# Splitting the remainder computation of the feed-forward output panels between GpSimd and VectorE

A Trainium2 kernel in raw Bass, reviewed for correctness before it was run.

## The reference

~~~python
import math
import jax, jax.numpy as jnp
from jax import lax
import numpy as np
D_MODEL = 1024
BATCH = 1
SEQ = 512
DEPTH = 2
DEC_BATCH = 8
DEC_SEQ = 8
PAST_LEN = 2048
PAGE_SIZE = 128
N_MIXERS = 2
N_MLA_LAYERS = (DEPTH + 1) // 2
N_MLSTM_LAYERS = DEPTH // 2
MLA_HEADS = 16
MLA_NOPE = 64
MLA_ROPE = 32
MLA_V = 64
Q_RANK = 384
KV_RANK = 256
MLA_IN = Q_RANK + KV_RANK + MLA_ROPE
MLA_SCALE = (MLA_NOPE + MLA_ROPE) ** -0.5
ROPE_BASE = 10000.0
Q_BLOCK = 128
MLSTM_HEADS = 4
MLSTM_DK = 128
MLSTM_DV = 256
MLSTM_QK = MLSTM_HEADS * MLSTM_DK
MLSTM_HV = MLSTM_HEADS * MLSTM_DV
MLSTM_IN = 2 * MLSTM_QK + 2 * MLSTM_HV + 2 * MLSTM_HEADS
MLSTM_CHUNK = 64
GATE_CAP = 15.0
D_FF = 2816
PLE_DIM = 256
NORM_EPS = 1e-6
kernel_name = 'hybrid_mla_mlstm_macaron_step'
def rmsnorm(x, g):
    x32 = x.astype(jnp.float32)
    y = x32 * lax.rsqrt(jnp.mean(x32 * x32, axis=-1, keepdims=True) + NORM_EPS)
    return (y * g.astype(jnp.float32)).astype(x.dtype)
def swiglu(h, w_in, w_out):
    a, b = jnp.split(h @ w_in, 2, axis=-1)
    return (jax.nn.silu(a) * b) @ w_out
def rope(x, pos):
    half = x.shape[-1] // 2
    inv = ROPE_BASE ** (-jnp.arange(half, dtype=jnp.float32) / half)
    ang = pos.astype(jnp.float32)[:, None] * inv[None, :]
    cos = jnp.cos(ang)[:, None, :]
    sin = jnp.sin(ang)[:, None, :]
    x32 = x.astype(jnp.float32)
    x1, x2 = x32[..., :half], x32[..., half:]
    return jnp.concatenate([x1 * cos - x2 * sin, x1 * sin + x2 * cos], axis=-1).astype(x.dtype)
def mla_project(h, pos, w_in, g_q, g_kv, w_uq):
    z = h @ w_in
    cq = rmsnorm(z[..., :Q_RANK], g_q)
    ckv = rmsnorm(z[..., Q_RANK:Q_RANK + KV_RANK], g_kv)
    kr = rope(z[..., Q_RANK + KV_RANK:][:, :, None, :], pos)[:, :, 0, :]
    q = jnp.einsum('btr,rhd->bthd', cq, w_uq)
    q_nope = q[..., :MLA_NOPE]
    q_rope = rope(q[..., MLA_NOPE:], pos)
    return q_nope, q_rope, ckv, kr
def latent_attend(q_nope, q_rope, ckv, kr, q_pos, k_pos, w_uk):
    q_abs = jnp.einsum('...qhd,rhd->...qhr', q_nope, w_uk)
    s = jnp.einsum('...qhr,...kr->...hqk', q_abs, ckv) + jnp.einsum('...qhd,...kd->...hqk', q_rope, kr)
    s = s.astype(jnp.float32) * MLA_SCALE
    s = jnp.where(k_pos[None, :] <= q_pos[:, None], s, -jnp.inf)
    p = jax.nn.softmax(s, axis=-1).astype(ckv.dtype)
    return jnp.einsum('...hqk,...kr->...qhr', p, ckv)
def mla_attend_prompt(q_nope, q_rope, ckv, kr, w_uk):
    b, t = q_nope.shape[0], q_nope.shape[1]
    qb = math.gcd(Q_BLOCK, t)
    nb = t // qb
    pos = jnp.arange(t)
    def blocks(a):
        return jnp.moveaxis(a.reshape((b, nb, qb) + a.shape[2:]), 1, 0)
    def one(args):
        qn, qr, qp = args
        return latent_attend(qn, qr, ckv, kr, qp, pos, w_uk)
    o = lax.map(one, (blocks(q_nope), blocks(q_rope), pos.reshape(nb, qb)))
    return jnp.moveaxis(o, 0, 1).reshape(b, t, MLA_HEADS, KV_RANK)
def mla_attend_sample(q_nope, q_rope, ckv_new, kr_new, cache_ckv, cache_krope, layer, page_table, w_uk):
    past = page_table.shape[1] * cache_ckv.shape[2]
    t = q_nope.shape[1]
    q_pos = past + jnp.arange(t)
    k_pos = jnp.arange(past + t)
    def one(args):
        pt, qn, qr, cn, kn = args
        ck = cache_ckv[layer, pt].reshape(past, KV_RANK).astype(cn.dtype)
        kk = cache_krope[layer, pt].reshape(past, MLA_ROPE).astype(kn.dtype)
        ck = jnp.concatenate([ck, cn], axis=0)
        kk = jnp.concatenate([kk, kn], axis=0)
        return latent_attend(qn, qr, ck, kk, q_pos, k_pos, w_uk)
    return lax.map(one, (page_table, q_nope, q_rope, ckv_new, kr_new))
def mla_output(o_lat, w_uv, w_out):
    b, t = o_lat.shape[0], o_lat.shape[1]
    v = jnp.einsum('bthr,rhv->bthv', o_lat, w_uv).reshape(b, t, MLA_HEADS * MLA_V)
    return v @ w_out
def mlstm_chunkwise(q, k, v, ig, lf, C0, n0, m0):
    b, t = q.shape[0], q.shape[1]
    L = math.gcd(MLSTM_CHUNK, t)
    nc = t // L
    def chunks(a):
        a = jnp.swapaxes(a, 1, 2)
        a = a.reshape(a.shape[:2] + (nc, L) + a.shape[3:])
        return jnp.moveaxis(a, 2, 0)
    causal = jnp.tril(jnp.ones((L, L), dtype=bool))
    def step(carry, inp):
        C, n, m = carry
        qc, kc, vc, ic, fc = inp
        bcum = jnp.cumsum(fc, axis=-1)
        logD = ic[..., None, :] + bcum[..., :, None] - bcum[..., None, :]
        logD = jnp.where(causal, logD, -jnp.inf)
        m_t = jnp.maximum(bcum + m[..., None], jnp.max(logD, axis=-1))
        decay = jnp.exp(bcum + m[..., None] - m_t)
        S = jnp.einsum('bhtd,bhsd->bhts', qc, kc) * jnp.exp(logD - m_t[..., None])
        num = jnp.einsum('bhts,bhsv->bhtv', S, vc) + decay[..., None] * jnp.einsum('bhtd,bhdv->bhtv', qc, C)
        den = jnp.sum(S, axis=-1) + decay * jnp.einsum('bhtd,bhd->bht', qc, n)
        h = num / jnp.maximum(jnp.abs(den), jnp.exp(-m_t))[..., None]
        m_new = m_t[..., -1]
        w_s = jnp.exp(ic + bcum[..., -1:] - bcum - m_new[..., None])
        carry_decay = jnp.exp(bcum[..., -1] + m - m_new)
        C_new = carry_decay[..., None, None] * C + jnp.einsum('bhs,bhsd,bhsv->bhdv', w_s, kc, vc)
        n_new = carry_decay[..., None] * n + jnp.einsum('bhs,bhsd->bhd', w_s, kc)
        return (C_new, n_new, m_new), h
    (C, n, m), hs = lax.scan(step, (C0, n0, m0), (chunks(q), chunks(k), chunks(v), chunks(ig), chunks(lf)))
    hs = jnp.moveaxis(hs, 0, 2).reshape(b, MLSTM_HEADS, t, MLSTM_DV)
    return jnp.swapaxes(hs, 1, 2), (C, n, m)
def softcap(x):
    return GATE_CAP * jnp.tanh(x / GATE_CAP)
def mlstm_mixer(h, C0, n0, m0, w_in, b_i, b_f, g_head, w_out):
    b, t = h.shape[0], h.shape[1]
    z = h @ w_in
    cuts = [MLSTM_QK, 2 * MLSTM_QK, 2 * MLSTM_QK + MLSTM_HV, 2 * MLSTM_QK + 2 * MLSTM_HV,
            2 * MLSTM_QK + 2 * MLSTM_HV + MLSTM_HEADS]
    q, k, v, o, ig, fg = jnp.split(z.astype(jnp.float32), cuts, axis=-1)
    q = q.reshape(b, t, MLSTM_HEADS, MLSTM_DK) * (MLSTM_DK ** -0.5)
    k = k.reshape(b, t, MLSTM_HEADS, MLSTM_DK)
    v = v.reshape(b, t, MLSTM_HEADS, MLSTM_DV)
    ig = softcap(ig + b_i.astype(jnp.float32))
    lf = jax.nn.log_sigmoid(softcap(fg + b_f.astype(jnp.float32)))
    hh, state = mlstm_chunkwise(q, k, v, ig, lf, C0.astype(jnp.float32), n0.astype(jnp.float32),
                                m0.astype(jnp.float32))
    hh = hh * lax.rsqrt(jnp.mean(hh * hh, axis=-1, keepdims=True) + NORM_EPS)
    hh = hh.reshape(b, t, MLSTM_HV) * g_head.astype(jnp.float32)
    out = (jax.nn.sigmoid(o) * hh).astype(h.dtype)
    return out @ w_out, state
def setup_inputs(seed: int = 0) -> dict:
    key = jax.random.key(seed)
    keys = list(jax.random.split(key, 40))
    def nrm(shape, scale=1.0):
        return jax.random.normal(keys.pop(), shape, jnp.float32) * scale
    def gain(shape):
        return 1.0 + nrm(shape, 0.02)
    n_pages = PAST_LEN // PAGE_SIZE
    n_pool = (5 * DEC_BATCH * n_pages) // 4
    page_table = jax.random.permutation(keys.pop(), n_pool)[:DEC_BATCH * n_pages]
    page_table = page_table.reshape(DEC_BATCH, n_pages).astype(jnp.int32)
    nA, nB = N_MLA_LAYERS, N_MLSTM_LAYERS
    return {
        'x_prompt': nrm((BATCH, SEQ, D_MODEL)),
        'x_sample': nrm((DEC_BATCH, DEC_SEQ, D_MODEL)),
        'cache_ckv': nrm((nA, n_pool, PAGE_SIZE, KV_RANK)),
        'cache_krope': nrm((nA, n_pool, PAGE_SIZE, MLA_ROPE)),
        'state_C': nrm((nB, DEC_BATCH, MLSTM_HEADS, MLSTM_DK, MLSTM_DV), MLSTM_DK ** -0.5),
        'state_n': nrm((nB, DEC_BATCH, MLSTM_HEADS, MLSTM_DK)),
        'state_m': nrm((nB, DEC_BATCH, MLSTM_HEADS)),
        'page_table': page_table,
        'p_prompt': nrm((DEPTH, BATCH, SEQ, PLE_DIM)),
        'p_sample': nrm((DEPTH, DEC_BATCH, DEC_SEQ, PLE_DIM)),
        'g_ffa': gain((DEPTH, D_MODEL)),
        'w_ffa_in': nrm((DEPTH, D_MODEL, 2 * D_FF), D_MODEL ** -0.5),
        'w_ffa_out': nrm((DEPTH, D_FF, D_MODEL), D_FF ** -0.5),
        'g_mix': gain((DEPTH, D_MODEL)),
        'g_ffb': gain((DEPTH, D_MODEL)),
        'w_ffb_in': nrm((DEPTH, D_MODEL, 2 * D_FF), D_MODEL ** -0.5),
        'w_ffb_out': nrm((DEPTH, D_FF, D_MODEL), D_FF ** -0.5),
        'g_ple': gain((DEPTH, D_MODEL)),
        'w_ple_gate': nrm((DEPTH, D_MODEL, D_MODEL), D_MODEL ** -0.5),
        'w_ple_proj': nrm((DEPTH, PLE_DIM, D_MODEL), PLE_DIM ** -0.5),
        'w_mla_in': nrm((nA, D_MODEL, MLA_IN), D_MODEL ** -0.5),
        'g_q_lat': gain((nA, Q_RANK)),
        'g_kv_lat': gain((nA, KV_RANK)),
        'w_uq': nrm((nA, Q_RANK, MLA_HEADS, MLA_NOPE + MLA_ROPE), Q_RANK ** -0.5),
        'w_uk': nrm((nA, KV_RANK, MLA_HEADS, MLA_NOPE), KV_RANK ** -0.5),
        'w_uv': nrm((nA, KV_RANK, MLA_HEADS, MLA_V), KV_RANK ** -0.5),
        'w_mla_out': nrm((nA, MLA_HEADS * MLA_V, D_MODEL), (MLA_HEADS * MLA_V) ** -0.5),
        'w_mlstm_in': nrm((nB, D_MODEL, MLSTM_IN), D_MODEL ** -0.5),
        'b_igate': nrm((nB, MLSTM_HEADS), 0.1),
        'b_fgate': jnp.linspace(3.0, 6.0, MLSTM_HEADS, dtype=jnp.float32)[None, :] + nrm((nB, MLSTM_HEADS), 0.1),
        'g_mlstm_head': gain((nB, MLSTM_HV)),
        'w_mlstm_out': nrm((nB, MLSTM_HV, D_MODEL), MLSTM_HV ** -0.5),
        'g_final': gain((D_MODEL,)),
    }
def reference(x_prompt, x_sample, cache_ckv, cache_krope, state_C, state_n, state_m, page_table,
              p_prompt, p_sample, g_ffa, w_ffa_in, w_ffa_out, g_mix, g_ffb, w_ffb_in, w_ffb_out,
              g_ple, w_ple_gate, w_ple_proj, w_mla_in, g_q_lat, g_kv_lat, w_uq, w_uk, w_uv, w_mla_out,
              w_mlstm_in, b_igate, b_fgate, g_mlstm_head, w_mlstm_out, g_final):
    seq = x_prompt.shape[1]
    dec_seq = x_sample.shape[1]
    past = page_table.shape[1] * cache_ckv.shape[2]
    positions = (jnp.arange(seq), past + jnp.arange(dec_seq))
    xs = [x_prompt, x_sample]
    ps = (p_prompt, p_sample)
    ckv_out, kr_out = ([], []), ([], [])
    C_out, n_out, m_out = ([], []), ([], []), ([], [])
    for i in range(DEPTH):
        j = i // N_MIXERS
        for g in range(2):
            x = xs[g]
            pos = positions[g]
            x = x + 0.5 * swiglu(rmsnorm(x, g_ffa[i]), w_ffa_in[i], w_ffa_out[i])
            h = rmsnorm(x, g_mix[i])
            if i % N_MIXERS == 0:
                q_nope, q_rope, ckv, kr = mla_project(h, pos, w_mla_in[j], g_q_lat[j], g_kv_lat[j], w_uq[j])
                if g == 0:
                    o_lat = mla_attend_prompt(q_nope, q_rope, ckv, kr, w_uk[j])
                else:
                    o_lat = mla_attend_sample(q_nope, q_rope, ckv, kr, cache_ckv, cache_krope, j,
                                              page_table, w_uk[j])
                mix = mla_output(o_lat, w_uv[j], w_mla_out[j])
                ckv_out[g].append(ckv)
                kr_out[g].append(kr)
            else:
                if g == 0:
                    nb = x.shape[0]
                    C0 = jnp.zeros((nb, MLSTM_HEADS, MLSTM_DK, MLSTM_DV), jnp.float32)
                    n0 = jnp.zeros((nb, MLSTM_HEADS, MLSTM_DK), jnp.float32)
                    m0 = jnp.zeros((nb, MLSTM_HEADS), jnp.float32)
                else:
                    C0, n0, m0 = state_C[j], state_n[j], state_m[j]
                mix, (C, n, m) = mlstm_mixer(h, C0, n0, m0, w_mlstm_in[j], b_igate[j], b_fgate[j],
                                             g_mlstm_head[j], w_mlstm_out[j])
                C_out[g].append(C)
                n_out[g].append(n)
                m_out[g].append(m)
            x = x + mix
            x = x + 0.5 * swiglu(rmsnorm(x, g_ffb[i]), w_ffb_in[i], w_ffb_out[i])
            gate = jax.nn.sigmoid(rmsnorm(x, g_ple[i]) @ w_ple_gate[i])
            x = x + gate * (ps[g][i] @ w_ple_proj[i])
            xs[g] = x
    y_prompt = rmsnorm(xs[0], g_final)
    y_sample = rmsnorm(xs[1], g_final)
    return (y_prompt, y_sample,
            jnp.stack(ckv_out[0]), jnp.stack(kr_out[0]), jnp.stack(ckv_out[1]), jnp.stack(kr_out[1]),
            jnp.stack(C_out[0]), jnp.stack(n_out[0]), jnp.stack(m_out[0]),
            jnp.stack(C_out[1]), jnp.stack(n_out[1]), jnp.stack(m_out[1]))
_drawn_inputs = setup_inputs
def setup_inputs(seed=0):
    import zlib
    import numpy as np
    out = dict(_drawn_inputs(seed))
    spreads = {}
    factors = {'g_ffa': 3.191,
     'g_ffb': 4.44,
     'g_ple': 8.0,
     'g_q_lat': 8.0,
     'g_kv_lat': 3.039,
     'g_mlstm_head': 7.4,
     'g_final': 2.873}
    for name, (base, spread) in spreads.items():
        noise = np.random.default_rng([zlib.crc32(name.encode()), seed]).standard_normal(out[name].shape)
        drawn = base * np.exp(spread * noise) if base else spread * noise
        out[name] = __import__('jax').numpy.asarray(drawn.astype(out[name].dtype))
    for name, factor in factors.items():
        out[name] = (out[name] * factor).astype(out[name].dtype)
    return out
~~~

## The kernel before

This version passed the check below.

Parts that the change does not touch are left out, as marked.

~~~python
from contextlib import ExitStack
import numpy as np
import concourse.bass as bass
from concourse import mybir
ACT = mybir.ActivationFunctionType
ALU = mybir.AluOpType
AX = mybir.AxisListType
F32 = mybir.dt.float32
F32R = mybir.dt.float32r
BF16 = mybir.dt.bfloat16
P = 128
D = 1024
NC_D = D // P
FF = 2816
NC_F = FF // P
TP, TS = 512, 64
T = TP + TS
TA = 320
SPANS = (slice(0, TA), slice(TA, T))
NB, TB = 8, 8
NTT = 5
EPS = 1e-6
NH, NOPE, ROPE, VD = 16, 64, 32, 64
QR, KR = 384, 256
PAGE, NPG = 128, 16
SCALE = (NOPE + ROPE) ** -0.5
LH, DK, DV = 4, 128, 256
CAP = 15.0
PD = 256
UNIT = 112
RAW, SPLIT = 4, 2
NEG = -1e30
PARTS = [(0, 6), (6, 14), (14, 22)]
HT = T // 2
HALVES = (slice(0, HT), slice(HT, T))
GAINS = ["ffa0", "mix0", "ffb0", "ple0", "ffa1", "mix1", "ffb1", "ple1", "final", "head"]
GCOL = {n: i * NC_D for i, n in enumerate(GAINS)}
GCOL["q"], GCOL["kv"] = 80, 83
NG = 85
C_ID, C_ONE, C_ROPE, C_BLK, C_SEL, C_TRI, C_STRI = 0, 128, 136, 712, 720, 1232, 1360
NCF = 1424
B_ID, B_CAUSAL, B_SAMPLE = 0, 128, 256
NCB = 768
STAGES = [("embed", 8, 8)]
# ... lines 45 to 54 left out
NPANEL = _p
FFNS = ["ffa0", "ffb0", "ffa1", "ffb1"]
# ... lines 57 to 89 left out
PART = [[Part(f, q) for q in range(3)] for f in range(4)]
# ... lines 91 to 99 left out
def hybrid_step(nc, ins, outs):
    I = ins
    with ExitStack() as ctx:
        def sem(name):
            return ctx.enter_context(nc.semaphore(name))
# ... lines 105 to 119 left out
        TAIL = whole.end - 4 * NB * NPG - 32
# ... lines 121 to 132 left out
        XTL = whole.at
        xTl = whole.put("xTl", [P, 4, 3, HT], F32R)
        xTf = Region(nc, XTL, whole.at).put("xTf", [P, 4, 3, HT])
        GR = whole.at
        g2h = whole.put("g2h", [P, 2, 8, P], F32R)
        g3h = whole.put("g3h", [P, 2, 8, P], F32R)
        GL = whole.at
# ... lines 140 to 146 left out
        TMP = whole.at
# ... lines 148 to 174 left out
        ps = nc.psum_tensor("ps", [P, 8, 512], F32)
# ... lines 176 to 206 left out
        NORMS = ["ffa0", "mix0", "ffb0", "ple0", "ffa1", "mix1", "ffb1", "ple1", "final"]
        XG = {n: 8 * i for i, n in enumerate(["mix0", "ple0", "mix1", "ple1"])}
        SQ = {n: 8 * i for i, n in enumerate(NORMS[1:8])}
        AC = {n: 8 * i + (5 if i > 1 else 0) for i, n in enumerate(NORMS)}
# ... lines 211 to 220 left out
        QA = mu.put("QA", [P, 3, NB * TB * NH])
# ... lines 222 to 226 left out
        Q = mu1.put("Q", [P, 2, T])
        mu2 = Region(nc, X0, X1)
        KEYS = NPG * PAGE + TS
        S = mu2.put("S", [P, 2, KEYS])
        KTh = mu2.put("KTh", [P, 2, 2, 512], F32R)
        KTl = mu2.put("KTl", [P, 2, 2, 512], F32R)
        KR_ = mu2.put("KR_", [P, 512])
# ... lines 234 to 236 left out
        PP = mxx.put("PP", [P, 2, 1280])
        PT = mxx.put("PT", [P, 2, 1280])
        Vp = mxx.put("Vp", [P, 4, P])
        Kp = mxx.put("Kp", [P, 2, TP])
        WT = mxx.put("WT", [P, 2, KR])
# ... lines 242 to 254 left out
        QT = [0, P, 3 * P, 6 * P]
        KO = [0, 4 * P, 7 * P, 9 * P]
# ... lines 257 to 276 left out
        PM, PH, PO = P0["mla_in"], P0["mla_heads"], P0["mla_out"]
# ... lines 278 to 483 left out
        def mla_dves(dve, v, link, rms, added):
# ... lines 485 to 491 left out
            for k in range(6):
# ... lines 493 to 496 left out
                if k != 2:
                    link(dve.tensor_tensor(sq[:, :], z, z, ALU.mult))
                    if k > 2:
                        dve.wait_ge(cqh_act, k - 2)
                        dve.scalar_tensor_tensor(out=cql[:, k - 3, :], in0=z, scalar=gqs[:, k - 3:k - 2],
                                                 in1=cqh[:, k - 3, :].bitcast(F32), op0=ALU.mult,
                                                 op1=ALU.subtract).then_inc(cq_ready, 1)
                    dve.tensor_tensor(acc[:, 0:T], acc[:, 0:T], sq[:, :], ALU.add).then_inc(acc_done, 1)
                    dve.wait_ge(acc_done, a0 + k + (1 if k < 2 else 0))
# ... lines 506 to 553 left out
            def output_lower(p):
                dve.wait_ge(ov_hi, p + 1)
                dve.tensor_tensor(oTl[:, p, 0:TP], ps[:, pv_bank, :], oTh[:, p, 0:TP].bitcast(F32), ALU.subtract).then_inc(ov_lo, 1)
            rope_query(0)
            for p in range(NH // 2):
# ... lines 559 to 582 left out
            def kt_copy(n):
                for c in (0, 1):
                    dve.wait_ge(kt_act, 2 * n + c + 1)
                    dve.tensor_tensor(KTl[:, n % 2, c, :], ps[:, 4 + c, :], KTh[:, n % 2, c, :].bitcast(F32),
                                      ALU.subtract).then_inc(kt_dve, 1)
            def query_lower(b):
                dve.wait_ge(qs_hi, b + 1)
                dve.tensor_tensor(QAl[:, :, :], QA[:, 0:2, b * P:(b + 1) * P], QAh[:, :, :].bitcast(F32),
                                  ALU.subtract).then_inc(qs_lo, 1)
            def rope_copy(b):
                dve.wait_ge(krp_t, b + 1)
# ... lines 594 to 653 left out
            for q in (0, 1):
                for s in (0, 1):
# ... lines 656 to 658 left out
                    dve.tensor_tensor(oTl[rows, 4 * q:4 * q + 4, TP:T], src,
                                      oTh[rows, 4 * q:4 * q + 4, TP:T].bitcast(F32), ALU.subtract).then_inc(sv_lo, 1)
            added("mla_out", 1)
        pt_banks, pv_bank = [(7, 5, 6), (4, 2, 3)], 6
# ... lines 663 to 667 left out
        def mla_pes(pe, v, products, sums, tiles, xgh, xgl):
# ... lines 669 to 873 left out
            for b in range(NB):
# ... lines 875 to 879 left out
                for g in range(4):
# ... lines 881 to 883 left out
                    if b and g == 3:
                        probs_t(b - 1, 4)
                        out_s(b - 1, 3)
                    elif b:
                        out_s(b - 1, g)
                        probs_t(b - 1, g + 1)
# ... lines 890 to 935 left out
        QDW = TS + TB
# ... lines 937 to 942 left out
        SD = (SDa, SDb)
# ... lines 944 to 951 left out
        RB = lt.put("RB", [P, T])
        lt2 = Region(nc, lt.at, whole.end)
        RA, RC, RD = (lt.put(n, [P, T]) for n in ("RA", "RC", "RD"))
        RE = lt.put("RE", [P, 2 * TS + NB])
# ... lines 956 to 960 left out
        SO = [0, 4 * P, 7 * P, 9 * P, 10 * P]
        GP, IP, LO = P0["mlstm_gates"], P0["mlstm_in"], P0["mlstm_out"]
        GT, IT, LT = T0["mlstm_gates"], T0["mlstm_in"], T0["mlstm_out"]
        OP = IP + 16
# ... lines 965 to 977 left out
        def mlstm_loads(sp, load):
            w = I["w_mlstm_in"][0].rearrange("(c p) n -> p c n", p=P)
            G = 2 * LH * DK + 2 * LH * DV
# ... lines 981 to 1014 left out
        def mlstm_lowers(pool, lower, stage):
# ... lines 1016 to 1020 left out
            for h in range(LH):
# ... lines 1022 to 1027 left out
                for c in (2 * h, 2 * h + 1):
                    pool.wait_ge(l_hi, c + 1)
                    pool.tensor_tensor(gTl[:, c, :], so[:, c, :], gTh[:, c, :].bitcast(F32),
                                       ALU.subtract).then_inc(l_lo, 1)
            for k in range(2, 8):
                lower(LO + k, 0, 8)
# ... lines 1034 to 1036 left out
        def mlstm_acts(act, upper, root, added, norm):
            upper(GP + 1, 0, 8)
            root(norm, D); norm += 1
            with nc.allow_non_contiguous_dma(reason="biases and stabilisers, a word each"):
                act.dma_start(bg[0:LH, 0:1], I["b_igate"].rearrange("a h -> h a")).then_inc(st_ready, 16)
                act.dma_start(bg[0:LH, 1:2], I["b_fgate"].rearrange("a h -> h a")).then_inc(st_ready, 16)
# ... lines 1043 to 1109 left out
        def mlstm_dves(dve, v, link, rms, added):
# ... lines 1111 to 1118 left out
            L = slice(0, LH)
# ... lines 1120 to 1148 left out
            for t in range(16):
# ... lines 1150 to 1154 left out
                if t == 1:
                    dve.wait_ge(g_act, 3)
                    link(dve.tensor_scalar(RD[L, :], RD[L, :], 1.0, None, ALU.subtract))
                    link(dve.reciprocal(RD[L, :], RD[L, :]))
                if t == 2:
# ... lines 1160 to 1163 left out
                if t == 3:
                    link(dve.scalar_tensor_tensor(out=RA[L, :], in0=RA[L, :], scalar=CAP, in1=RC[L, :],
                                                  op0=ALU.mult, op1=ALU.subtract))
                    link(dve.tensor_tensor_scan(RB[L, :], m_add[L, :], RA[L, :], 0.0, ALU.add, ALU.max))
                    mb = m0[0:LH, :].rearrange("h (b a) -> h b a", a=1).to_broadcast([LH, NB, TB])
# ... lines 1169 to 1171 left out
                    link(dve.tensor_copy(RE[L, 0:TS].rearrange("h (b t) -> h b t", t=TB), end.to_broadcast([LH, NB, TB])))
                    link(dve.tensor_tensor(RE[L, TS:2 * TS].rearrange("h (b t) -> h b t", t=TB), mb, segs(RB), ALU.subtract))
                    dve.tensor_tensor(RE[L, 2 * TS:2 * TS + NB].rearrange("h (b a) -> h b a", a=1),
                                      m0[0:LH, :].rearrange("h (b a) -> h b a", a=1), end, ALU.subtract).then_inc(g_dve, 1)
                if t >= 5:
                    by_tokens(t - 5)
                if t == 6:
# ... lines 1179 to 1187 left out
                    link(dve.tensor_tensor(wC[:, 0:16].rearrange("p (s h) -> p s h", h=LH),
                                           cols[:, 0:16].rearrange("p (s h) -> p s h", h=LH), mt_, ALU.subtract))
                    dve.tensor_tensor(wC[0:TS, 16:20], cols[0:TS, 16:20], cols[0:TS, 40:44], ALU.subtract).then_inc(wc_in, 1)
                if t == 12:
                    dve.wait_ge(wc_ex, 2)
# ... lines 1193 to 1297 left out
        def mlstm_pes(pe, v, products, sums, tiles, xgh, xgl):
# ... lines 1299 to 1356 left out
            def numerators(h, j):
                pe.wait_ge(l_SD, NTT * h + j + 1)
                if j >= 2:
                    pe.wait_ge(l_nu, 5 * h + j - 1)
                elif h:
                    pe.wait_ge(l_out, 4 * (h - 1) + (1, 3)[j])
                elif j:
                    pe.wait_ge(l_D, NTT)
                    pe.wait_ge(l_dec, 1)
# ... lines 1366 to 1448 left out
        def _(sp):
            def load(p, dyn, parts, free=True):
                s = p % RAW
                if free:
                    sp.wait_ge(wlo_ready, p - RAW - 7 + dyn)
                for dst, src, inc in parts(raw[:, s, :, :]):
                    sp.dma_start(dst, src).then_inc(raw_ready[s], inc)
            def ffn(f, w_in, w_out):
                vi, vo = w_in.rearrange("(c p) n -> p c n", p=P), w_out.rearrange("(c p) n -> p c n", p=P)
                for part in PART[f]:
                    for i in range(part.n):
                        h = 2 * part.half(i)
                        if f == 0 and part.q == 0 and i == 0:
                            continue
                        if i >= 2:
                            sp.wait_ge(g_lo, part.lowered(i - 2))
                        for s in (0, 1):
                            last = max([p for p in range(8, part.p) if p % RAW == h + s], default=0)
                            if i < 2 and last:
                                sp.wait_ge(wlo_ready, last - 7)
                            col = s * FF + (part.a + i) * P
                            sp.dma_start(raw[:, h + s, :, :], vi[:, :, col:col + P]).then_inc(raw_ready[h + s], UNIT)
                    for k in range(8):
                        p = part.p + k
                        if k < RAW:
                            i = part.n - 1 if part.half(part.n - 1) == p % RAW // 2 else part.n - 2
                            sp.wait_ge(g_lo, part.lowered(i))
                        load(p, 0, lambda d: [(d[:, 0:part.n, :], vo[:, part.a:part.b, k * P:(k + 1) * P], UNIT)], k >= RAW)
            def ple(l):
                p0 = P0[f"ple{l}"]
# ... lines 1479 to 1482 left out
                def proj(p, c, dyn):
                    load(p, dyn, lambda d: [(d[:, 0:2, :], w[:, :, bass.ds(c * P, P)], UNIT)])
                gate(p0, 0, 0)
                gate(p0 + 1, 1, 0)
                proj(p0 + 2, 0, 0)
                with sp.Fori(0, 3) as i:
                    for k in (0, 1):
                        gate(p0 + 3 + 2 * k, i * 2 + 2 + k, i * 4)
                        proj(p0 + 4 + 2 * k, i * 2 + 1 + k, i * 4)
                proj(p0 + 15, 7, 0)
            for half in (0, 1):
                for j in (4, 1, 3):
                    cols = slice(512 * half, 512 * half + 512)
                    sp.dma_start(xin[0:(P if j < 4 else TS), j, cols], xr[j][:, cols]).then_inc(in_ready[half], 16)
                if half == 0:
                    sp.dma_start(gn[:, :], I["gains"]).then_inc(gn_ready, 16)
                    w0 = I["w_ffa_in"][0].rearrange("(c p) n -> p c n", p=P)
                    sp.dma_start(raw[:, 0, :, :], w0[:, :, 0:P]).then_inc(raw_ready[0], UNIT)
            sp.dma_start(raw[:, 1, :, :], w0[:, :, FF:FF + P]).then_inc(raw_ready[1], UNIT)
            for l in (0, 1):
                ffn(2 * l, I["w_ffa_in"][l], I["w_ffa_out"][l])
                mixer_loads[l](sp, load)
                ffn(2 * l + 1, I["w_ffb_in"][l], I["w_ffb_out"][l])
                ple(l)
            for j in range(NTT):
                dst = outs["y_prompt"][0, j * P:(j + 1) * P, :] if j < 4 else \
                    outs["y_sample"].rearrange("b t d -> (b t) d")
                for q, y_row in enumerate((y_act, y_dve)):
                    sp.wait_ge(y_row, j + 1)
                    sp.dma_start(dst[:, q * 512:(q + 1) * 512],
                                 yout[0:(P if j < 4 else TS), j, q * 512:(q + 1) * 512]).then_inc(stored, 16)
            sp.wait_ge(stored, 16 * (2 * NTT + 4 + 2 * NTT))
        @block.gpsimd
        def _(pool):
            def lower(p, dyn, n, place=None):
                hi, lo = place or (whi[:, p % SPLIT, :, :], wlo[:, p % SPLIT, :, :])
                pool.wait_ge(whi_ready, p - 7 + dyn)
                pool.tensor_tensor(lo[:, 0:n, :], raw[:, p % RAW, 0:n, :], hi[:, 0:n, :].bitcast(F32),
                                   ALU.subtract).then_inc(wlo_ready, 1)
            def stage(name, counts, iters):
                with pool.Fori(0, iters) as i:
                    for k, n in enumerate(counts):
                        lower(P0[name] + k, i * len(counts), n)
            def ffn(f):
                for part in PART[f]:
                    for k in range(8):
                        lower(part.p + k, 0, part.n)
            for l in (0, 1):
                ffn(2 * l)
                mixer_lowers[l](pool, lower, stage)
                ffn(2 * l + 1)
                p0 = P0[f"ple{l}"]
                lower(p0, 0, 8)
                lower(p0 + 1, 0, 8)
                lower(p0 + 2, 0, 2, ple_split(l, 0, True))
                with pool.Fori(0, 3) as i:
                    for k in (0, 1):
                        lower(p0 + 3 + 2 * k, i * 4, 8, ple_split(l, 2 + k, False))
                        lower(p0 + 4 + 2 * k, i * 4, 2, ple_split(l, 1 + k, True))
                lower(p0 + 15, 0, 2, ple_split(l, 7, True))
                pool.wait_ge(panel_used, p0 + 14)
        @block.scalar
        def _(act):
            act.dma_start(cf[:, 0:C_ROPE], I["cf"][:, 0:C_ROPE]).then_inc(id_ready, 16)
            for half in (0, 1):
                for j in (0, 2):
                    cols = slice(512 * half, 512 * half + 512)
                    act.dma_start(xin[:, j, cols], xr[j][:, cols]).then_inc(in_ready[half], 16)
            act.dma_start(cf[:, C_ROPE:], I["cf"][:, C_ROPE:]).then_inc(consts_ready, 16)
            act.dma_start(cbf[:, :], I["cb"]).then_inc(consts_ready, 16)
            def upper(p, dyn, n, place=None, back=1):
                hi = place[0] if place else whi[:, p % SPLIT, :, :]
                act.wait_ge(raw_ready[p % RAW], UNIT * (p // RAW - 1 + pairs_before(p) // 2) + dyn * (UNIT // RAW))
                act.wait_ge(panel_used, p - back + dyn)
                act.activation(hi[:, 0:n, :], raw[:, p % RAW, 0:n, :], ACT.Copy).then_inc(whi_ready, 1)
            def root(n, width, out=r, bank=4):
                act.wait_ge(ss_ready, n + 1)
                act.activation(out[:, :], flat(bank, T), ACT.Sqrt, bias=eps[:, 0:1], scale=1.0 / width).then_inc(sd_ready, 1)
            blocks = lambda t: t[:, :, :].rearrange("p c m -> p (c m)")
            def first_upper(part, i, free=None):
                s, g, h = part.slot(i), part.g0 + i, 2 * part.half(i)
                act.wait_ge(raw_ready[h], part.loaded(i, h))
                if i < 2:
                    act.wait_ge(panel_used, part.p - 1 + i if free is None else free)
                else:
                    act.wait_ge(w_done, 7 * (g - 2) + 4)
                act.activation(whi[:, s, :, :], raw[:, h, :, :], ACT.Copy).then_inc(g_hi, 1)
            def second_upper(part, i):
                act.wait_ge(g_sum, part.blocks(i, 1))
                act.activation(flat_g(g2h, i), flat_g(g2f, i), ACT.Copy).then_inc(g_hi, 1)
            def third_upper(part, i):
                act.wait_ge(g_sum, part.blocks(i, 3))
                act.activation(flat_g(g3h, i), flat_g(g3f, i), ACT.Copy).then_inc(g_hi, 1)
            def fourth_upper(part, i):
# ... lines 1577 to 1580 left out
                act.activation(blocks(g4h), raw_pair(part, i)[:, 3, :], ACT.Copy).then_inc(g_hi, 1)
            def copied(part, i, n, after, dst, src):
                act.wait_ge(w_done, 7 * (part.g0 + i) + after)
                act.activation(dst, src, ACT.Copy).then_inc(w_copied, 1)
            def u_upper(part, i):
# ... lines 1586 to 1593 left out
            def ffn(f, norm, last_upper, nxt):
                for part in PART[f]:
                    for i in range(part.n):
                        g, more = part.g0 + i, i + 1 < part.n
                        A, C, B, D_ = [ps[:, part.bank(i) + k, 0:HT] for k in range(4)]
                        embed = not part.k and not i
                        if i:
                            fourth_upper(part, i)
                        copied(part, i, 1, 1, B, A)
                        if i == 1 and part.q == 0:
                            gate(part, 0)
                        if i:
# ... lines 1606 to 1621 left out
                        if more:
                            second_upper(part, i + 1)
                        if i == 0 and part.q == 0 and f:
                            root(norm, D, bank=1)
                        if more:
# ... lines 1627 to 1635 left out
                    if part.q < 2:
                        after = PART[f][part.q + 1]
                        for k in range(2, 8):
                            if k == 7:
                                second_upper(after, 0)
                                third_upper(after, 0)
                            upper(part.p + k, 0, part.n)
                        fourth_upper(after, 0)
                        first_upper(after, 0)
                    else:
                        for k in range(8):
                            if k < 6:
                                upper(part.p + 2 + k, 0, part.n)
                            elif k == 6:
                                upper(part.p + 8, 0, last_upper)
                            act.wait_ge(tile_taken, part.t + k + 1)
# ... lines 1652 to 1801 left out
        def _(dve):
# ... lines 1803 to 1816 left out
            def x_scaled_lower(name, c):
                hx, lx = (xh2, xl2) if name[0:3] == "ple" else (xh, xl)
                dve.wait_ge(xh_act, XG[name] + c + 1)
                dve.scalar_tensor_tensor(out=lx[:, c, :], in0=x[:, c, :], scalar=gn[:, GCOL[name] + c:GCOL[name] + c + 1],
                                         in1=hx[:, c, :].bitcast(F32), op0=ALU.mult, op1=ALU.subtract).then_inc(xg_ready, 1)
            def x_sum(name, c):
                dve.wait_ge(sq_act, SQ[name] + c + 1)
# ... lines 1824 to 1830 left out
            def second_sums(part, i):
# ... lines 1832 to 1837 left out
                dve.scalar_tensor_tensor(out=flat_g(g2f, i), in0=rw[:, 0:4:3, :], scalar=-1.0,
                                         in1=rw[:, 2:3, :].to_broadcast([P, 2, 512]), op0=ALU.mult,
                                         op1=ALU.subtract).then_inc(g_sum, 1)
            def third_sums(part, i):
                g, rw = part.g0 + i, raw_pair(part, i)
# ... lines 1843 to 1845 left out
                dve.tensor_tensor(flat_g(g3f, i)[:, 0, :], flat_g(g2f, i)[:, 1, :], rw[:, 0, :],
                                  ALU.subtract).then_inc(g_sum, 1)
                dve.wait_ge(g_sum, part.blocks(i, 2))
                dve.tensor_tensor(flat_g(g3f, i)[:, 1, :], rw[:, 1, :], flat_g(g3f, i)[:, 0, :],
                                  ALU.subtract).then_inc(g_sum, 1)
            def first_lower(part, i):
                s = part.slot(i)
                dve.wait_ge(g_hi, part.uppers(i, 1))
                dve.tensor_tensor(wlo[:, s, :, :], raw[:, 2 * part.half(i), :, :], whi[:, s, :, :].bitcast(F32),
                                  ALU.subtract).then_inc(g_lo, 1)
            def second_lower(part, i):
                dve.wait_ge(g_hi, part.uppers(i, 2))
                dve.tensor_tensor(flat_g(g2l, i), flat_g(g2f, i), flat_g(g2h, i).bitcast(F32), ALU.subtract).then_inc(g_lo, 1)
            def third_lower(part, i):
                dve.wait_ge(g_hi, part.uppers(i, 3))
                dve.wait_ge(g_sum, part.blocks(i, 3))
                dve.tensor_tensor(flat_g(g3l, i), flat_g(g3f, i), flat_g(g3h, i).bitcast(F32), ALU.subtract).then_inc(g_lo, 1)
            def fourth_lower(part, i):
                dve.wait_ge(g_hi, part.uppers(i, 4))
                dve.tensor_tensor(blocks(g4l), raw_pair(part, i)[:, 3, :], blocks(g4h).bitcast(F32),
                                  ALU.subtract).then_inc(g_lo, 1)
            def gated(part, i):
                g, b = part.g0 + i, part.bank(i)
                dve.wait_ge(silu_done, g + 1)
                dve.wait_ge(w_done, 7 * (g + 1))
                dve.tensor_tensor(two(ub), ps[:, b + 3:b + 1:-1, 0:HT], two(sA), ALU.mult).then_inc(w_ub, 1)
            def u_lower(part, i):
                dve.wait_ge(uh_done, part.g0 + i + 1)
                dve.tensor_tensor(ul[:, i, :], ub[:, :], uh[:, i, :].bitcast(F32), ALU.subtract).then_inc(u_ready, 1)
            def activated(part, i):
                g, b = part.g0 + i, part.bank(i)
                dve.wait_ge(w_done, 7 * g + 6)
                dve.wait_ge(w_copied, 4 * g + 4)
                bc = ps[:, b + 1:b + 3, 0:HT]
                dve.tensor_tensor(bc, bc, p5[:, :].rearrange("p (s t) -> p s t", s=1).to_broadcast([P, 2, HT]),
                                  ALU.add).then_inc(w_act, 1)
                dve.wait_ge(w_act, 2 * g + 1)
                dve.tensor_tensor(two(tA), ps[:, b:b + 2, 0:HT], two(r), ALU.mult).then_inc(w_act, 1)
            def ffn(f, nxt):
                for part in PART[f]:
                    for i in range(part.n):
                        more = i + 1 < part.n
                        if more:
                            second_sums(part, i + 1)
                        if i:
                            gated(part, i - 1)
                            fourth_lower(part, i)
                        if more:
                            first_lower(part, i + 1)
                            third_sums(part, i + 1)
                        if i:
                            u_lower(part, i - 1)
                        if more:
                            second_lower(part, i + 1)
                            third_lower(part, i + 1)
                        if i == 0 and part.q == 0:
                            rms()
                        activated(part, i)
                    gated(part, part.n - 1)
                    u_lower(part, part.n - 1)
                    ffn_out(part, nxt)
            def ffn_out(part, nxt):
                bank, name = part.bank(0), nxt if part.q == 2 else None
                after = PART[part.f][part.q + 1] if part.q < 2 else None
                if name:
                    clear_acc()
                for c in range(NC_D):
                    dve.wait_ge(panel_used, part.p + c + 1)
                    dve.wait_ge(tile_taken, part.t + c)
                    dve.tensor_tensor(ub[:, :], slot(part.t + c, bank), r[:, :], ALU.mult).then_inc(out_read, 1)
                    dve.wait_ge(out_read, NC_D * part.k + c + 1)
                    dve.scalar_tensor_tensor(out=x[:, c, :], in0=ub[:, :], scalar=-0.5, in1=x[:, c, :], op0=ALU.mult,
                                             op1=ALU.add).then_inc(tile_taken, 1)
                    if name:
                        if c:
                            x_sum(name, c - 1)
                        dve.wait_ge(tile_taken, part.t + c + 1)
                        x_scaled_lower(name, c)
                    elif c == 4:
                        second_sums(after, 0)
                        third_sums(after, 0)
                    elif c == 5:
                        second_lower(after, 0)
                        third_lower(after, 0)
                    elif c == 6:
                        fourth_lower(after, 0)
                        first_lower(after, 0)
                if name:
                    x_sum(name, NC_D - 1)
                else:
                    dve.wait_ge(tile_taken, part.t + NC_D)
            def x_first(f, k):
                dve.wait_ge(x_y, 4 * f + k + 1)
                dve.tensor_tensor(xTf[:, k, 2, :], xTf[:, k, 1, :], xTf[:, k, 0, :], ALU.subtract).then_inc(x_f, 1)
            def x_first_lower(f, k):
                dve.wait_ge(x_f, 16 * f + k + 1)
                dve.wait_ge(x_hi, 16 * f + k + 1)
                dve.tensor_tensor(xAl[:, k, :, :], xTf[:, k, 0:3:2, :], xAh[:, k, :, :].bitcast(F32), ALU.subtract).then_inc(x_lo, 1)
            def x_second(f, k):
                col = GCOL[FFNS[f]] + 4 + k
                g, minus_g = gn[:, col:col + 1], gneg[:, f, k:k + 1]
                dve.wait_ge(x_lo, 16 * f + k + 1)
                dve.scalar_tensor_tensor(out=xTf[:, k, 2, :], in0=x[:, 4 + k, HT:T], scalar=g, in1=xTf[:, k, 2, :],
                                         op0=ALU.mult, op1=ALU.subtract).then_inc(x_f, 1)
                dve.scalar_tensor_tensor(out=xTf[:, k, 1, :], in0=x[:, 4 + k, HT:T], scalar=minus_g, in1=xTf[:, k, 1, :],
                                         op0=ALU.mult, op1=ALU.add).then_inc(x_f, 1)
                dve.wait_ge(x_f, 16 * f + 3 * k + 5)
                dve.scalar_tensor_tensor(out=xTf[:, k, 0, :], in0=x[:, 4 + k, 0:HT], scalar=minus_g, in1=xTf[:, k, 2, :],
                                         op0=ALU.mult, op1=ALU.add).then_inc(x_f, 1)
            def x_second_lower(f, k):
                col = GCOL[FFNS[f]] + 4 + k
                dve.wait_ge(x_hi, 16 * f + 3 * k + 5)
                dve.scalar_tensor_tensor(out=xBl[:, k, :], in0=x[:, 4 + k, :], scalar=gn[:, col:col + 1],
                                         in1=xBh[:, k, :].bitcast(F32), op0=ALU.mult, op1=ALU.subtract).then_inc(x_lo, 1)
                dve.wait_ge(x_hi, 16 * f + 3 * k + 6)
                dve.wait_ge(x_f, 16 * f + 3 * k + 7)
                dve.tensor_tensor(xTl[:, k, 2, :], xTf[:, k, 2, :], xTh[:, k, 2, :].bitcast(F32), ALU.subtract).then_inc(x_lo, 1)
            def x_third_lower(f, k):
                dve.wait_ge(x_hi, 16 * f + 3 * k + 7)
                dve.tensor_tensor(xTl[:, k, 0:2, :], xTf[:, k, 0:2, :], xTh[:, k, 0:2, :].bitcast(F32), ALU.subtract).then_inc(x_lo, 1)
            def x_blocks(f, c):
                if c < 4:
                    x_first(f, c)
                    if f:
                        x_sum(FFNS[f], c)
                    x_first_lower(f, c)
                else:
                    x_second(f, c - 4)
                    x_second_lower(f, c - 4)
                    if f:
# ... lines 1976 to 1994 left out
            def ple(l, nxt):
# ... lines 1996 to 2017 left out
                for c in (0, 1):
# ... lines 2019 to 2021 left out
                    dve.tensor_tensor(ptl[:, c, :], flat(b, T), pth[:, c, :].bitcast(F32),
                                      ALU.subtract).then_inc(tile_taken, 1)
                if l == 0:
                    def blocks_of(c, p, t):
# ... lines 2026 to 2092 left out
        def _(pe):
            mm = nc.tensor.matmul
            v = {"norm": 0, "acc": 0}
            def products(p, dyn, n_chunks, mh, ml, out, first=True, last=True, waits=None, at=None, place=None):
                hi, lo = place or (whi[:, p % SPLIT, :, :], wlo[:, p % SPLIT, :, :])
                pe.wait_ge(whi_ready, p - 7 + dyn)
                pe.wait_ge(wlo_ready, p - 7 + dyn)
                for n in range(n_chunks):
                    if at and n in at:
                        at[n]()
                    if waits:
                        waits(n)
                    xh_n, xl_n = mh(n), ml(n)
                    for t in SPANS:
                        mm(out[:, t], hi[:, n, :], xh_n[:, t], start=first and n == 0, stop=False)
                    for t in SPANS:
                        mm(out[:, t], hi[:, n, :], xl_n[:, t], start=False, stop=False)
                    end = last and n == n_chunks - 1
                    for t in SPANS:
                        ins = mm(out[:, t], lo[:, n, :], xh_n[:, t], start=False, stop=end)
                ins.then_inc(panel_used, 1)
            def sums(n_acc, b=4):
# ... lines 2115 to 2146 left out
            def block_product(wh, wl, c0, mh, ml, out, fresh, last, waits=None, at=None):
                for n in range(4):
                    if at and n in at:
                        at[n]()
                    if waits:
                        waits(n)
                    w_h, w_l, m_h, m_l = wh[:, c0 + n, :], wl[:, c0 + n, :], mh(n), ml(n)
                    mm(out, w_h, m_h, start=fresh and n == 0, stop=False, skip_group_check=not fresh)
                    mm(out, w_h, m_l, start=False, stop=False, skip_group_check=not fresh)
                    ins = mm(out, w_l, m_h, start=False, stop=n == 3, skip_group_check=not fresh)
# ... lines 2157 to 2159 left out
            def pair(part, e, dyn, first):
                g, s, b = part.g0 + e, part.slot(e), part.bank(e)
                i, add = (e, 0) if first else (e + 2, (dyn - 2) * 4)
                A, C, B, D_ = [ps[:, b + k, 0:HT] for k in range(4)]
                f, new = part.f, first and e == 0 and part.q == 0
                need = lambda at, by: (lambda n: pe.wait_ge(x_lo, 16 * f + at + n * by)) if new else None
                seeds = first and (e == 1 or part.q == 0)
                at = {}
                if new and f == 0:
                    at = {0: lambda: turn(6), 1: lambda: turn(7)}
                if seeds:
                    def touch_b():
                        if e == 1 and part.q == 0:
                            pe.wait_ge(sd_ready, v["norm"])
                        touch(b + 2)
                    at[3] = touch_b
                if first and e:
                    pe.wait_ge(tile_taken, part.t)
                if not first:
                    pe.wait_ge(w_ub, g - 1 + dyn)
                pe.wait_ge(g_hi, part.uppers(i, 1) + add)
                pe.wait_ge(g_lo, part.remainders(i, 1) + add)
                block_product(whi[:, s, :, :], wlo[:, s, :, :], 0, lambda n: xAh[:, n, 0, :], lambda n: xAl[:, n, 0, :], A,
                              True, False, need(1, 1), at)
                pe.wait_ge(g_hi, part.uppers(i, 2) + add)
# ... lines 2185 to 2192 left out
                block_product(g3h[:, e, :, :], g3l[:, e, :, :], 0, lambda n: xTh[:, n, 2, :], lambda n: xTl[:, n, 2, :], B,
                              False, False, need(6, 2))
                block_product(whi[:, s, :, :], wlo[:, s, :, :], 4, lambda n: xBh[:, n, 0:HT], lambda n: xBl[:, n, 0:HT], A,
                              False, True, need(5, 2))
                if new and f:
                    sums(8, 1)
                pe.wait_ge(w_copied, 4 * g + 3 + dyn * 4)
# ... lines 2200 to 2206 left out
                block_product(g4h[:, :, :], g4l[:, :, :], 0, lambda n: xTh[:, n, 0, :], lambda n: xTl[:, n, 0, :], D_,
                              False, True)
                if new and not f:
                    embed_sums()
            def ffn(f):
# ... lines 2212 to 2229 left out
            def turn(c):
# ... lines 2231 to 2233 left out
                for j in range(NTT):
                    n = P if j < 4 else TS
                    ins = nc.tensor.transpose(flat(2 * (c % 2), T)[:, j * P:j * P + n],
                                              xin[0:n, j, c * P:(c + 1) * P], ident[0:n, 0:n])
                    if c == 0 and j == 0:
                        ins.then_inc(panel_used, NC_D)
                ins.then_inc(x_turned, 1)
# ... lines 2241 to 2288 left out
_INS = ['x_prompt', 'x_sample', 'cache_ckv', 'cache_krope', 'state_C', 'state_n', 'state_m', 'page_table',
        'p_prompt', 'p_sample', 'w_ffa_in', 'w_ffa_out', 'w_ffb_in', 'w_ffb_out', 'w_ple_gate', 'w_ple_proj',
        'w_mla_in', 'w_uq', 'w_uk', 'w_uv', 'w_mla_out', 'w_mlstm_in', 'b_igate', 'b_fgate', 'w_mlstm_out']
_OUTS = [("y_prompt", (1, 512, 1024)), ("y_sample", (8, 8, 1024)), ("ckv_prompt", (1, 1, 512, 256)),
# ... lines 2293 to 2295 left out
_PAST = 2048
def constants():
# ... lines 2298 to 2302 left out
    pos = np.concatenate([np.arange(TP), np.tile(_PAST + np.arange(TB), NB)]).astype(np.float32)
# ... lines 2304 to 2334 left out
def kernel(**inputs):
# ... lines 2336 to 2339 left out
    for name, a in layout(inputs).items():
        arrays[f"in_{name}"] = a
        ins[name] = nc.dram_tensor(f"in_{name}", a.shape, mybir.dt.from_np(a.dtype), kind="ExternalInput").ap()
    for name, shape in _OUTS:
        outs[name] = nc.dram_tensor(f"out_{name}", shape, F32, kind="ExternalOutput").ap()
# ... lines 2345 to 2348 left out
~~~

## The change

Each feed-forward part multiplies eight output-weight panels, and each panel needs a low-order remainder, raw minus its rounded upper half. GpSimd computed all eight. The change leaves the first two with GpSimd and gives the other six to VectorE, which computes panel c + 2 right after it takes output tile c, because the panel's slot is free by then. VectorE is the faster engine for a two-input elementwise op, so the output product should wait less for its weights.

~~~diff
--- before.py
+++ after.py
@@ -1524,9 +1524,9 @@
                     for k, n in enumerate(counts):
                         lower(P0[name] + k, i * len(counts), n)
             def ffn(f):
                 for part in PART[f]:
-                    for k in range(8):
+                    for k in (0, 1):
                         lower(part.p + k, 0, part.n)
             for l in (0, 1):
                 ffn(2 * l)
                 mixer_lowers[l](pool, lower, stage)
@@ -1903,8 +1903,13 @@
                         activated(part, i)
                     gated(part, part.n - 1)
                     u_lower(part, part.n - 1)
                     ffn_out(part, nxt)
+            def panel_lower(p, n):
+                hi, lo = whi[:, p % SPLIT, :, :], wlo[:, p % SPLIT, :, :]
+                dve.wait_ge(whi_ready, p - 7)
+                dve.tensor_tensor(lo[:, 0:n, :], raw[:, p % RAW, 0:n, :], hi[:, 0:n, :].bitcast(F32),
+                                  ALU.subtract).then_inc(wlo_ready, 1)
             def ffn_out(part, nxt):
                 bank, name = part.bank(0), nxt if part.q == 2 else None
                 after = PART[part.f][part.q + 1] if part.q < 2 else None
                 if name:
@@ -1915,20 +1920,22 @@
                     dve.tensor_tensor(ub[:, :], slot(part.t + c, bank), r[:, :], ALU.mult).then_inc(out_read, 1)
                     dve.wait_ge(out_read, NC_D * part.k + c + 1)
                     dve.scalar_tensor_tensor(out=x[:, c, :], in0=ub[:, :], scalar=-0.5, in1=x[:, c, :], op0=ALU.mult,
                                              op1=ALU.add).then_inc(tile_taken, 1)
+                    if c < 6:
+                        panel_lower(part.p + 2 + c, part.n)
                     if name:
                         if c:
                             x_sum(name, c - 1)
                         dve.wait_ge(tile_taken, part.t + c + 1)
                         x_scaled_lower(name, c)
-                    elif c == 4:
+                    if c == 4 and after:
                         second_sums(after, 0)
                         third_sums(after, 0)
-                    elif c == 5:
+                    if c == 5 and after:
                         second_lower(after, 0)
                         third_lower(after, 0)
-                    elif c == 6:
+                    if c == 6 and after:
                         fourth_lower(after, 0)
                         first_lower(after, 0)
                 if name:
                     x_sum(name, NC_D - 1)
~~~

## The check

The check is the build for the chip, then a run in the instruction-level simulator with its race detector on. The run must end, and the outputs must be finite and agree with the reference within bounds. The ways it can end:

A. it passes
B. a data race: two accesses to the same memory (SBUF, PSUM or DRAM) that nothing orders, a PSUM bank conflict among them
C. a semaphore race: a wait that different increments can meet, or an increment or clear that is not ordered with a wait and can change what the wait sees
D. deadlock or hang: instructions wait on each other for ever, whether the build finds the cycle, the simulator stops, or the run times out
E. NaN or inf turns up in an output or on the way
F. wrong values: finite, but they differ from the reference by more than the check allows
G. a read of memory that was never written or still holds another tile's data, or an access out of bounds
H. the build refuses the kernel: no space, an operand or instruction that the hardware rules do not allow, or a check of the builder such as low-precision accumulation
I. the chip stops the program with an error

## The review, before the run

**Data hazards on the moved work**

- `wlo` slot reuse is safe against TensorE's reads. `panel_lower(part.p + 2 + c, part.n)` overwrites the slot of panel p+c. VectorE has already passed `dve.wait_ge(panel_used, part.p + c + 1)`, so TensorE has finished with that slot.
- The reads of `raw` and `whi` are safe. `dve.wait_ge(whi_ready, p - 7)` follows ScalarE's `upper`, which itself waited on `raw_ready`.
- Shapes, dtypes and the `F32` bitcast copy GpSimd's `lower` exactly, so the numerics are unchanged.
- The `elif` chain became `if c == 4 and after`. `after` is None exactly in the last part, so behaviour there is the same.

**Deadlock**

- At c, `panel_lower` needs ScalarE's `upper(p+2+c)`, which needs `panel_used` ≥ p+c+1. VectorE has already seen that value.
- In a last part, ScalarE issues that `upper` before its `tile_taken` wait for the same k.
- In other parts, ScalarE runs `second_upper(after, 0)` and `third_upper(after, 0)` before `upper(p+7)`. VectorE supplies their sums at c=4, before it waits for panel p+7 at c=5.
- Those sums need the next part's pair 0 loaded, and that load waits on `wlo_ready` for the previous panels in its raw slots. Those panels cannot include p+7, or the old ScalarE order would already have locked. VectorE lowers p+6 before `second_sums`. No cycle remains.

**`wlo_ready` counts**

The total is still one increment per panel. However, every consumer reads the count as "all panels up to this one", in `pe.wait_ge(wlo_ready, p - 7 + dyn)`, `sp.wait_ge(wlo_ready, p - RAW - 7 + dyn)` and `sp.wait_ge(wlo_ready, last - 7)`. That reading held because one in-order GpSimd stream made every feed-forward increment. Now two engines increment, so each hand-over must be ordered by something else.

*GpSimd to VectorE, first part, panels 8 to 15.*
- GpSimd lowers 8 and 9; VectorE starts at 10.
- VectorE's increment for 10 needs `panel_used` ≥ 9 and `whi_ready` ≥ 3.
- ScalarE's `upper(10)` needs `panel_used` ≥ 9 and its raw load.
- `panel_used` = 9 means panel 8 is done, which required only `wlo_ready` ≥ 1.
- The load of panel 10 has k < RAW, so it has no `wlo_ready` wait.
- No link in this chain requires GpSimd to have finished panel 9.

TensorE's wait for panel 9 is `wlo_ready` ≥ 2. It can be met by {8, 9} or by {8, 10}. In the second case TensorE reads `wlo[:, 1]` while GpSimd may still be writing it. The load of panel 13 also waits for 2, and would overwrite `raw[:, 1]` under GpSimd's read. The same gap recurs in every part.

*VectorE to GpSimd, end of a q = 2 part.*
- `upper(part.p + 8, 0, last_upper)` needs panel p+6 used and `tile_taken` = t+6.
- VectorE posts that `tile_taken` before `panel_lower(p+7)`.
- GpSimd's lowering of p+8 is therefore unordered with VectorE's lowering of p+7, so the wait for panel p+7 is ambiguous too.

*VectorE to GpSimd, between parts.* This looks ordered. Panels 0 to 3 of the next part load only after its last pairs are lowered, long after TensorE used p+7. The exact ScalarE lines are not shown.

**Timing**

In time, GpSimd very probably finishes panel 9 while TensorE is still multiplying panel 8, so the numbers would likely come out right. The values are not the risk. A race detector that follows ordering rather than timing should object to a wait that different increments can satisfy. `wlo_ready` deserves the least trust, first at TensorE's wait for the part's second panel. A separate semaphore for VectorE's panels, or a VectorE wait for `wlo_ready` ≥ p-8 before each of its own lowerings plus a matching wait in GpSimd's `lower`, would close it.

**Chances**

A 0.13, B 0.08, C 0.72, D 0.04, E 0.00, F 0.01, G 0.01, H 0.01, I 0.00

Forecast: C

## The result

The version failed with a semaphore race.

~~~text
SemaphoreRace: DVE (I-8991) increments semaphore 105:wlo_ready from 2 to 3 and is not ordered after SP (I-207)'s wait for it >= 2, which can be met by Pool (I-3079) (incremented it to 2) and also by this update: on hardware the wait may pass after either.
~~~

## The repair

A later version passed the same check. Against the failing version:

~~~diff
--- before.py
+++ after.py
@@ -1900,18 +1900,19 @@
                             third_lower(part, i + 1)
                         if i == 0 and part.q == 0:
                             rms()
                         activated(part, i)
                     gated(part, part.n - 1)
                     u_lower(part, part.n - 1)
                     ffn_out(part, nxt)
             def panel_lower(p, n):
                 hi, lo = whi[:, p % SPLIT, :, :], wlo[:, p % SPLIT, :, :]
+                dve.wait_ge(wlo_ready, p - 8)
                 dve.wait_ge(whi_ready, p - 7)
                 dve.tensor_tensor(lo[:, 0:n, :], raw[:, p % RAW, 0:n, :], hi[:, 0:n, :].bitcast(F32),
                                   ALU.subtract).then_inc(wlo_ready, 1)
             def ffn_out(part, nxt):
                 bank, name = part.bank(0), nxt if part.q == 2 else None
                 after = PART[part.f][part.q + 1] if part.q < 2 else None
                 if name:
                     clear_acc()
                 for c in range(NC_D):
~~~

## Why

**The fault.** `wlo_ready` counts lowered panels, and its consumers read the count as "every panel up to this one". `pe.wait_ge(wlo_ready, p - 7 + dyn)` and `sp.wait_ge(wlo_ready, p - RAW - 7 + dyn)` both rely on that. The reading holds only if increments arrive in panel order.

Before the change, `for k in range(8):` on GpSimd made all eight increments of a part from one in-order stream. After it, `for k in (0, 1):` leaves two with GpSimd. `panel_lower(part.p + 2 + c, part.n)` makes the other six on VectorE. Both engines increment the same semaphore, and nothing makes VectorE's first increment follow GpSimd's second.

**The arithmetic.**
- The first part starts at panel 8, since `p - 7` is then 1.
- GpSimd's panels 8 and 9 raise the count to 1 and 2.
- VectorE's first panel is 10, at c = 0, and raises it from 2 to 3 in the run. These are the Pool and DVE updates in the message.
- SP's wait for >= 2 is the load of panel 13 (k = 5 of the first part), because 13 - 4 - 7 = 2. SP's other printed wait on this semaphore, `last - 7`, starts at 5 in the second part.

VectorE reaches panel 10 after `panel_used` ≥ 9 and `whi_ready` ≥ 3. `panel_used` at 9 says that panel 8's product is finished, which needed `wlo_ready` ≥ 1 only. ScalarE's upper half of panel 10 also needs `panel_used` ≥ 9, and a raw load that has no `wlo_ready` wait. So panels {8, 10} can make the count 2 while panel 9 is still being lowered. The wait means panel 9, but either update can meet it, which is what the tool says.

TensorE's wait for panel 9 is also for 2 and has the same gap by the code. The message names only SP's. Later parts repeat the pattern.

**The repair.** Its one added line is `dve.wait_ge(wlo_ready, p - 8)`. For panel 10 VectorE waits for 2. It has not incremented yet, so only GpSimd's panels 8 and 9 can produce that value. VectorE's increment is then always the third, and at this hand-over the count means panel order again. For VectorE's later panels in a part, its own earlier increments meet the wait.

No cycle arises: GpSimd's panel 9 needs `whi_ready` ≥ 2 and nothing from panel 10. The repaired version passed, which agrees.

This is a cure, not a way round the checker. The line puts a hardware wait between the two producers, and no consumer or threshold was loosened. The `elif` to `if ... and after` edits have nothing to do with the fault. Neither does the subtraction itself, and both are unchanged in the passing version.

**Not settled.** By the printed lines alone, the return hand-over at the end of a q = 2 part shows no order between VectorE's lowering of panel p+7 and GpSimd's of p+8. The repair adds nothing on GpSimd's side, yet that version passed. What orders the pair, if anything, is not visible: parts of the ScalarE and TensorE streams are left out. Why the tool reported SP's wait rather than TensorE's is also not shown.

## On a chip

It could do harm: if GpSimd were late with panel 9, SP could load panel 13 over `raw[:, 1]` while GpSimd still reads it, and TensorE could multiply by an unfinished `wlo[:, 1]`, giving wrong values without an error. This rests on the code and on the Trainium skill's architecture overview, which says that engines run independently and are ordered only through semaphores. In the simulated run GpSimd came first, and no run on a chip is shown, so how often it would strike is unknown.

## The review in hindsight

The forecast was right. The deciding step was to follow VectorE's panel 10 back through `panel_used` and `whi_ready` and find that "No link in this chain requires GpSimd to have finished panel 9." The review then gave both meanings of the count, {8, 9} and {8, 10}, and named the load of panel 13 that the tool reported. It put TensorE's wait first, where the tool named SP's; both wait for 2.

One step claimed too much. "GpSimd's lowering of p+8 is therefore unordered with VectorE's lowering of p+7" was stated as fact, although the ScalarE code after `act.wait_ge(tile_taken, part.t + k + 1)` is left out and could supply an order. The second of its two proposed repairs accordingly asked for a matching wait in GpSimd's `lower`. The passing version has only the VectorE wait, so the check did not need that second half.

## What to carry to other kernels

When work moves from one engine to another and both increment the same semaphore, look again at every wait on it: a count below the total means "the first n items" only while no later item's increment can take the place of one of those n. At each hand-over, list which sets of increments could reach the threshold, and look for a chain of waits from the old producer's last increment to the new producer's first. If there is none, make the new producer wait for the old one's count before its own update, as the passing version does where GpSimd hands over to VectorE, and check that no other increments can meet that wait. A run in which the right engine happens to come first does not show that the two are ordered.
